# A change to a kernel

A Trainium2 kernel in raw Bass. Each change is traced through the code before it is run; then its result is given, and at the end why.

## The inputs

From the reference program:

~~~python
D_MODEL = 1024
BATCH = 1
SEQ = 512
DEPTH = 2
N_A_LAYERS = DEPTH // 2
N_B_LAYERS = DEPTH - N_A_LAYERS
Q_BLOCK = 128
NEG_INF = -1e30
NORM_EPS = 1e-6
NSA_HEADS = 16
NSA_GROUPS = 4
NSA_HPG = NSA_HEADS // NSA_GROUPS
NSA_DH = 64
CMP_BLOCK = 32
CMP_STRIDE = 16
CMP_HIDDEN = 256
SLC_BLOCK = 64
SLC_TOP = 16
WINDOW = 512
FORCE_SCORE = 1e4
NSA_IN_WIDTH = NSA_HEADS * NSA_DH + 6 * NSA_GROUPS * NSA_DH + 3 * NSA_HEADS
MLA_HEADS = 8
QK_NOPE = 128
QK_ROPE = 64
MLA_V = 128
Q_LORA = 384
KV_LORA = 256
ROPE_THETA = 10000.0
FFN_HIDDEN = -(-8 * D_MODEL // (3 * 256)) * 256
_gather_bg = jax.vmap(jax.vmap(lambda src, idx: src[idx]))
N_MIXERS = 2
N_GDN_LAYERS = (DEPTH + N_MIXERS - 1) // N_MIXERS
N_GLA_LAYERS = DEPTH // N_MIXERS
CHUNK = 64
CONV_K = 4
GDN_HEADS = 8
GDN_DK = 128
GDN_DV = 256
GDN_KEY = GDN_HEADS * GDN_DK
GDN_VAL = GDN_HEADS * GDN_DV
GDN_QKV = 2 * GDN_KEY + GDN_VAL
GDN_IN = GDN_QKV + GDN_VAL + 2 * GDN_HEADS
GLA_HEADS = 4
GLA_DK = 128
GLA_DV = 256
def setup_inputs(seed=0):
    out = dict(first_inputs(seed))
    for name, value in second_inputs(seed + 1).items():
        if name != "x":
            out[name + "_2"] = value
    return out
def setup_inputs(seed=0):
    import zlib
    import numpy as np
    out = dict(_drawn_inputs(seed))
    spreads = {}
    factors = {'a_attn_norm': 3.999,
     'a_q_norm': 8.0,
     'a_kcmp_norm': 8.0,
     'a_kslc_norm': 8.0,
     'a_kwin_norm': 8.0,
     'a_cmp_pos_k': 8.0,
     'a_cmp_pos_v': 5.612,
     'a_cmp_k_b1': 8.0,
     'a_cmp_v_b1': 8.0,
     'kv_norm': 8.0,
     'kv_c_norm': 8.0,
     'kv_k_norm': 8.0,
     'b_attn_norm': 8.0,
     'b_q_a_norm': 8.0,
     'b_q_norm': 8.0,
     'gdn_norm_w_2': 8.0,
     'gla_b_gk_2': 6.682,
     'gla_norm_w_2': 8.0}
    for name, (base, spread) in spreads.items():
        noise = np.random.default_rng([zlib.crc32(name.encode()), seed]).standard_normal(out[name].shape)
        drawn = base * np.exp(spread * noise) if base else spread * noise
        out[name] = jnp.asarray(drawn.astype(out[name].dtype))
    for name, factor in factors.items():
        out[name] = (out[name] * factor).astype(out[name].dtype)
    return out
~~~

## The kernel

This version passes the check below. Parts that the changes do not touch are left out, as marked.

~~~python
from contextlib import ExitStack
import numpy as np
import concourse.bass as bass
from concourse import mybir
P = 128
F32, F32R = mybir.dt.float32, mybir.dt.float32r
ALU = mybir.AluOpType
ACT = mybir.ActivationFunctionType
AX_X = mybir.AxisListType.X
T = 512
D = 1024
TT = T // P
DC = D // P
# ... lines 14 to 23 left out
FFN = 2816
FC = FFN // P
GDN_HEADS, GDN_DK, GDN_DV = 8, 128, 256
GLA_HEADS, GLA_DK, GLA_DV, GLA_RANK = 4, 128, 256, 16
NORM_EPS, LN_EPS, RMS_EPS, L2_EPS = 1e-6, 1e-5, 1e-6, 1e-6
# ... lines 29 to 71 left out
def build_in(nc, io, ctx):
# ... lines 73 to 80 left out
    def S(name):
        if name not in sems:
            sems[name] = nc.alloc_semaphore(name + half[0])
        return sems[name]
    xT = sb("xT", DC, T)
# ... lines 86 to 88 left out
    ident = sb("ident", P)
    ones = sb("ones", P)
    mean_of = sb("mean_of", P)
    var = sb("var", T)
# ... lines 93 to 102 left out
    ps = ctx.enter_context(nc.psum_tensor("ps", [P, 8, 512], F32))
# ... lines 104 to 128 left out
    def V(name, k=0, n=1):
        return vec[:, VEC[name][0] + k:VEC[name][0] + k + n]
# ... lines 131 to 147 left out
    mm = nc.tensor.matmul
    def high(out, src):
        return nc.vector.tensor_copy(out, src)
    def low(out, src, hi, engine=nc.vector):
# ... lines 152 to 157 left out
        mm(out, w_hi, x_hi, start=start, stop=False, skip_group_check=skip_group_check)
        mm(out, w_hi, x_lo, start=False, stop=False, skip_group_check=skip_group_check)
        return mm(out, w_lo, x_hi, start=False, stop=stop, skip_group_check=skip_group_check)
    def split_panel(dve, link, slot, i=0):
# ... lines 162 to 169 left out
    def token_sums(out, squares):
        for t in range(TT):
            for e, sq in enumerate(squares):
                last = mm(out[:, t:t + 1], sq[:, t * P:(t + 1) * P], ones[0:sq.shape[0], 0:1], start=e == 0, stop=e == len(squares) - 1)
        return last
# ... lines 175 to 177 left out
    NJ = CMP_BLOCK
# ... lines 179 to 246 left out
        before = [u for u in range(w) if TURNS[u][2] == TURNS[w][2]]
# ... lines 248 to 299 left out
    def sp_nsa(sp):
# ... lines 301 to 304 left out
        def x_chunk(c):
            sp.dma_start(xT[:, c, :], io["x"][:, c, :]).then_inc(S(f"x{c}_landed"), 16)
# ... lines 307 to 331 left out
    def pe_nsa(pe):
# ... lines 333 to 513 left out
        def values(v):
            pair, pieces = pair_step(v)
            bank = 6 + pair % 2
            if v % PAIR_STEPS == 0:
# ... lines 518 to 523 left out
                rows = slice(pair % 2 * 2 * NJ, (pair % 2 + 1) * 2 * NJ)
# ... lines 525 to 587 left out
    def act_nsa(act):
        def upper_x(c):
            act.wait_ge(S(f"x{c}_landed"), 16)
            nc.scalar.activation(h_hi[:, c, :], xT[:, c, :], ACT.Copy, scale=V("a_attn_norm", c)).then_inc(S("n_x_upper"), 1)
            nc.scalar.activation(n_squares[:, c, :], xT[:, c, :], ACT.Square).then_inc(S("n_x_square"), 1)
        def upper(p):
            slot, i = nsa_slot(p)
            act.wait_ge(landed[slot], (act_panels.done[slot] + i + 1) * 16)
            nc.scalar.copy(hi_ring[slot][:, :, :], ring[slot][:, :, :]).then_inc(S("n_upper"), 1)
# ... lines 597 to 609 left out
        def std(p):
# ... lines 611 to 613 left out
            nc.scalar.activation(at, at, ACT.Sqrt).then_inc(S("n_std"), 1)
        def save_keys(p, t):
            await_turned(act, (p, t))
            br = p - N_KSL
            nc.scalar.activation(kT[:, br * GROUPS:(br + 1) * GROUPS, tok(t)], ps[:, turn_bank((p, t)), :].rearrange("p (g n) -> p g n", g=GROUPS),
                                 ACT.Copy, scale=V(("kslc_norm", "kwin_norm")[br])).then_inc(S("n_read_a"), 1)
# ... lines 620 to 638 left out
        def save_pc(g):
            await_turned(act, ("pc", g))
            nc.scalar.copy(pcT[:, g, :], ps[:, turn_bank(("pc", g)), :]).then_inc(S("n_read_a"), 1)
# ... lines 642 to 645 left out
        nc.scalar.copy(flat2(gate_hi[:, :, :]), gate_w).then_inc(S("n_gate_upper"), 1)
# ... lines 647 to 649 left out
        nc.scalar.copy(gate_rows, ps[0:3 * HEADS, turn_bank("gate_rows"), :]).then_inc(S("n_read_a"), 1)
# ... lines 651 to 653 left out
        nc.scalar.activation(n_rstd, n_rstd, ACT.Sqrt).then_inc(S("n_rstd"), 1)
# ... lines 655 to 701 left out
        nc.scalar.activation(kc_sum, kc_sum, ACT.Sqrt).then_inc(S("n_kcmp_scalar"), 1)
# ... lines 703 to 722 left out
        def turned(v):
# ... lines 724 to 726 left out
            nc.scalar.copy(pT[v % 2][:, :, :], ps[:, 4:6, :]).then_inc(S("n_pT"), 1)
        def upper_out(n):
# ... lines 729 to 731 left out
            rows = slice(n % 4 * 4, n % 4 * 4 + 4)
            nc.scalar.copy(hi_ring[slot][:, rows, :], ring[slot][:, rows, :]).then_inc(S("n_upper"), 1)
        def upper_o(pair):
            act.wait_ge(S("n_valued"), (pair + 1) * PAIR_STEPS)
            nc.scalar.copy(h_hi[:, pair, :], ps[:, 6 + pair % 2, :]).then_inc(S("n_o_upper"), 1)
# ... lines 737 to 761 left out
    def dve_nsa(dve, link):
# ... lines 763 to 799 left out
        nc.vector.tensor_scalar(n_eps, x_sum, NORM_EPS / D, NORM_EPS * NORM_EPS, ALU.mult, ALU.add).then_inc(S("n_read_x"), 1)
        dve.wait_ge(S("n_read_x"), 1)
        nc.vector.tensor_scalar(n_rstd, x_sum, 1.0 / D, NORM_EPS, ALU.mult, ALU.add).then_inc(S("n_rvar"), 1)
        dve.wait_ge(S("n_rstd"), 1)
        nc.vector.reciprocal(n_r, n_rstd).then_inc(S("n_r"), 1)
# ... lines 805 to 843 left out
        def normed(p):
# ... lines 845 to 890 left out
        normed(N_KW)
# ... lines 892 to 894 left out
        normed(N_Q0)
# ... lines 896 to 902 left out
        nc.vector.tensor_scalar(kc_sum, kc_sum, 1.0 / DH, NORM_EPS, ALU.mult, ALU.add).then_inc(S("n_kcmp_vector"), 1)
        dve.wait_ge(S("n_kcmp_scalar"), 2)
        link(nc.vector.reciprocal(kc_sum, kc_sum))
# ... lines 906 to 908 left out
        for half in range(2):
            last = nc.vector.tensor_scalar(by_group(kbd)[:, :, half, :], ps[:, turn_bank("kcmp"), 0:P].rearrange("p (g j) -> p g j", g=GROUPS),
                                           V("kcmp_norm"), mask_k[:, half:half + 1], ALU.mult, ALU.mult)
# ... lines 912 to 918 left out
        normed(N_Q[1])
# ... lines 920 to 928 left out
        normed(N_Q[2])
# ... lines 930 to 951 left out
        def inverse_sums(v):
            dve.wait_ge(S("n_exp"), ops_before(v + 1))
            sums = psum[v % NB][:, 0:2 * len(pair_step(v)[1])]
            nc.vector.reciprocal(sums, sums).then_inc(S("n_inv"), 1)
# ... lines 956 to 965 left out
        def lower_out(n):
            slot, i = nsa_slot(N_OUT + n // 4)
            dve.wait_ge(S("n_upper"), uppers.index(N_OUT) + n + 1)
            rows = slice(n % 4 * 4, n % 4 * 4 + 4)
            low(lo_ring[slot][:, rows, :], ring[slot][:, rows, :], hi_ring[slot][:, rows, :]).then_inc(split[slot] if n % 4 == 3 else S("out_lower"), 1)
# ... lines 971 to 1013 left out
        dve_ffn_start(dve, link, "ffn0", "ffn_norm0", out_ready)
# ... lines 1015 to 1040 left out
    X11, X21, X22, U1, T2, T3, T4 = range(7)
# ... lines 1042 to 1057 left out
    ffn_x = {"ffn0": (late_x[0][1], late_x[1][1]), "ffn1": (upper_half[1], lower_half[1])}
    ffn_x = {f: [part.rearrange("p (k t) -> p k t", k=DC) for part in parts] for f, parts in ffn_x.items()}
    ffn_act = {"ffn0": tiles(late_x[0][0]) + tiles(late_x[1][0]), "ffn1": tiles(upper_half[0]) + tiles(lower_half[0])}
    ffn_act = {f: [six[:, n, :] for n in range(6)] + later for f, later in ffn_act.items()}
    low_of = {"ffn0": {X11: (ahead6, 0), U1: (ahead6, 1), X21: (ahead6, 2), X22: (ahead6, 3), T2: (upper_half, 0), T3: (upper_half, 1), T4: (upper_half, 2)},
              "ffn1": {X11: (all14, 8), U1: (all14, 9), X21: (all14, 10), X22: (all14, 11), T2: (all14, 0), T3: (all14, 1), T4: (all14, 2)}}
    high_of = {"ffn0": {X11: (ahead6, 4), X21: (ahead6, 5), X22: (lower_half, 0), U1: (lower_half, 1), T2: (lower_half, 2), T3: (lower_half, 3), T4: (upper_half, 3)},
               "ffn1": {X11: (all14, 12), X21: (all14, 13), X22: (all14, 3), U1: (all14, 4), T2: (all14, 5), T3: (all14, 6), T4: (all14, 7)}}
    x_plain = {f: [piece(*low_of[f][x])[0] for x in range(7)] for f in low_of}
    x_low = {f: [piece(*low_of[f][x])[1] for x in range(7)] for f in low_of}
    x_high = {f: [piece(*high_of[f][x])[1] for x in range(7)] for f in high_of}
    x_by_halves = {"ffn0": (ahead6[0], 0), "ffn1": (all14[0], 8)}
    def act_parts(f, n):
        hi, lo = [flat2(part[f][(X11, X21)[n // 2]]) for part in (x_high, x_low)]
        cols = slice(n % 2 * T, (n % 2 + 1) * T)
        return hi[:, cols], lo[:, cols]
# ... lines 1074 to 1079 stand in the diff
    GU_SLOTS = {"ffn0": (3, 0, 2), "ffn1": (0, 2, 3)}
    DOWN_SLOTS = {"ffn0": (0, 2, 3, 1), "ffn1": (2, 3, 0, 1)}
    GU_BANKS = [(0, 1), (2, 3), (4, 5)]
    Y_BANK, SUM_BANK = 6, 7
    def gu_slot(f, b):
        return GU_SLOTS[f][b % 3]
    def gu_count(f, slot):
# ... lines 1087 to 1097 left out
    def ffn_split(f, p):
        return sum(gu_slot(f, b) == down_slot(f, p) for b in range(PLAIN_PANELS)) + p // SLOTS
    def nth(b):
        return b - PLAIN_PANELS + 1
    SUM_ORDER = ("s1", "s3", "s2", "s4")
    def summed(name, b):
        return (b - PLAIN_PANELS) * len(SUM_ORDER) + SUM_ORDER.index(name) + 1
    HIGH_ORDER = ("m11", "m12", "m22", "s1", "s3", "s2", "s4")
    def raised(name, b):
        return (b - PLAIN_PANELS) * len(HIGH_ORDER) + HIGH_ORDER.index(name) + 1
    EARLY_LOWS, LATE_LOWS = ("m11", "s1", "m12"), ("s2", "s3", "s4", "m22")
    FIRST_LOWS = [(name, PLAIN_PANELS + later) for name, later in
                  (("m11", 0), ("m12", 0), ("s1", 0), ("s2", 0), ("m11", 1), ("m12", 1), ("s3", 0), ("s4", 0), ("s1", 1), ("m22", 0))]
    LOW_AT = {key: n + 1 for n, key in enumerate(FIRST_LOWS)}
    for panel in range(PLAIN_PANELS + 1, FC):
# ... lines 1113 to 1115 left out
            for name in EARLY_LOWS:
                LOW_AT[name, panel + 1] = len(LOW_AT) + 1
    PRODUCT_AT, OUT_AT, COMBINED_AT = {}, {}, {}
    for panel in range(PLAIN_PANELS - 1, FC):
        for table, names in [(PRODUCT_AT, (("p6", 0), ("p2", 1), ("p7", 0), ("p3", 0), ("p5", 1))), (OUT_AT, (("u2", 0), ("y", 1), ("p5", 1))),
                             (COMBINED_AT, (("c22", 0), ("c11", 1), ("c12", 0)))]:
# ... lines 1122 to 1128 stand in the diff
    FFN_DONE.update({f"top{n}": 16 * sum(b % 3 == n for b in range(PLAIN_PANELS, FC)) for n in range(3)})
    def after(f, name, n):
        return n + (FFN_DONE[name] if f == "ffn1" else 0)
    X_HIGH_ORDER = (X11, X21, X22, U1, T3, T2, T4)
    X_LOW_ORDER = (X11, X21, U1, T2, T3, X22, T4)
    def block_of(ring_part, slot, n):
        return flat2(ring_part[slot][:, :, :])[:, n * BLOCK_COLS:(n + 1) * BLOCK_COLS]
    def weights(f, name, b):
# ... lines 1137 to 1141 left out
        if (b - PLAIN_PANELS) % 2 == 0:
# ... lines 1143 to 1146 left out
    def sp_ffn(sp, f):
        src = io[f"{f}_gate_up_w"]
        for b in range(FC):
            slot, i = gu_slot(f, b), b // 3
            if b < PLAIN_PANELS:
# ... lines 1152 to 1154 left out
            if b < 2 * PLAIN_PANELS:
# ... lines 1156 to 1169 left out
    def act_ffn_start(act, f, gain):
        for c in range(DC):
            act.wait_ge(S("ffn_x_added"), after(f, "x_added", c + 1))
            nc.scalar.activation(ffn_x[f][0][:, c, :], xT[:, c, :], ACT.Copy, scale=V(gain, c)).then_inc(S("ffn_x_upper"), 1)
            if c >= 3:
                act.wait_ge(S("ffn_squares_added"), after(f, "squares_added", c - 2))
            nc.scalar.activation(ffn_square[c % 2] if c else ffn_total, xT[:, c, :], ACT.Square).then_inc(S("ffn_squared"), 1)
    def dve_ffn_start(dve, link, f, gain, out_ready):
        x_hi, x_lo = ffn_x[f]
        for n in range(DC + 1):
            if n < DC:
                out_ready(n)
                nc.vector.tensor_tensor(xT[:, n, :], xT[:, n, :], ps[:, n, :], ALU.add).then_inc(S("ffn_x_added"), 1)
            if n:
                c = n - 1
                dve.wait_ge(S("ffn_x_upper"), after(f, "x_upper", n))
                nc.vector.scalar_tensor_tensor(x_lo[:, c, :], xT[:, c, :], V(gain, c), x_hi[:, c, :].bitcast(F32), ALU.mult, ALU.subtract)\
                    .then_inc(S("ffn_x_split"), 1)
            if n >= 2:
                dve.wait_ge(S("ffn_squared"), after(f, "squared", n))
                if n > 2:
                    dve.wait_ge(S("ffn_squares_added"), after(f, "squares_added", n - 2))
                nc.vector.tensor_tensor(ffn_total, ffn_total, ffn_square[(n - 1) % 2], ALU.add).then_inc(S("ffn_squares_added"), 1)
            if n == 4:
                dve.wait_ge(S("ffn_x_added"), after(f, "x_added", 4))
                dve.sem_inc(S("ffn_pair_free"))
                dve.sem_inc(S("ffn_pair_free"))
            if n == 6:
                dve.wait_ge(S("ffn_x_added"), after(f, "x_added", 6))
# ... lines 1199 to 1201 left out
    def pe_ffn(pe, f):
        x_hi, x_lo = ffn_x[f]
        def plain(b):
            slot = gu_slot(f, b)
            w_hi, w_lo = split_ready(pe, slot, b // 3)
            pe.wait_ge(S("ffn_pair_free"), after(f, "pair_free", b + 1))
            for up in range(2):
                for k in range(DC):
                    if b == 0 and not up:
                        pe.wait_ge(S("ffn_x_split"), after(f, "x_split", k + 1))
                    last = mm3(ps[:, GU_BANKS[b][up], :], (w_hi[:, up * DC + k, :], w_lo[:, up * DC + k, :]), (x_hi[:, k, :], x_lo[:, k, :]), k == 0, k == DC - 1)
# ... lines 1213 to 1219 stand in the diff
            pe.wait_ge(S("ffn_low"), after(f, "low", LOW_AT[name, b]))
            if b == PLAIN_PANELS:
                pe.wait_ge(S("ffn_x_low"), after(f, "x_low", X_LOW_ORDER.index(x) + 1))
            for k in range(KQ):
                rows = slice(k * P, (k + 1) * P)
                last = mm3(ps[:, bank, 0:HT], (w_hi[:, rows], w_lo[:, rows]), (x_high[f][x][:, k, :], x_low[f][x][:, k, :]), begins and k == 0, k == KQ - 1,
                           skip_group_check=not begins)
            return last
        def first(b):
            pe.wait_ge(S("ffn_pair_free"), after(f, "pair_free", b + 1))
            product(b, "m11", X11, GU_BANKS[b % 3][0], True)
        def second(b):
            if nth(b) > 1:
                pe.wait_ge(S("ffn_moved_out"), after(f, "moved_out", OUT_AT["y", b - 1]))
            product(b, "m12", X21, Y_BANK, True).then_inc(S("ffn_product"), 1)
# ... lines 1235 to 1242 left out
        def third(b):
            pe.wait_ge(S("ffn_moved_out"), after(f, "moved_out", OUT_AT["p5", b]))
            product(b, "s4", X22, GU_BANKS[b % 3][1], False).then_inc(S("ffn_product"), 1)
# ... lines 1246 to 1272 left out
        for b in range(PLAIN_PANELS):
            plain(b)
        first(PLAIN_PANELS)
        second(PLAIN_PANELS)
        fifth(PLAIN_PANELS)
        for b in range(PLAIN_PANELS, FC - 1):
# ... lines 1279 to 1287 left out
        pe.wait_ge(S("ffn_pair_free"), after(f, "pair_free", PLAIN_PANELS + FC - 2))
        down_first(SUM_BANK, 2)
# ... lines 1290 to 1294 left out
        pe.wait_ge(S("ffn_pair_free"), after(f, "pair_free", PLAIN_PANELS + FC - 1))
# ... lines 1296 to 1299 left out
        pe.wait_ge(S("ffn_pair_free"), after(f, "pair_free", PLAIN_PANELS + FC))
# ... lines 1301 to 1307 left out
        for b in range(PLAIN_PANELS):
# ... lines 1309 to 1311 left out
    def act_ffn(act, f):
        def raise_x(x):
            if x in (X11, X21, X22):
                act.wait_ge(S("ffn_normed"), after(f, "normed", KQ if x == X11 else DC))
            else:
                act.wait_ge(S("ffn_x_summed"), after(f, "x_summed", (T3, U1, T2, T4).index(x) + 1))
            nc.scalar.activation(x_high[f][x], x_plain[f][x], ACT.Copy, scale=-1.0 if x == T2 else 1.0).then_inc(S("ffn_x_high"), 1)
        def raise_w(b, *names):
            for name in names:
# ... lines 1321 to 1324 left out
                else:
                    act.wait_ge(S("ffn_sum"), after(f, "sum", summed(name, b)))
                plain, _, hi = weights(f, name, b)
                nc.scalar.copy(hi, plain).then_inc(S("ffn_high"), 1)
        def silu(b):
            if b < PLAIN_PANELS:
                act.wait_ge(S("ffn_scaled"), after(f, "scaled", b + 1))
# ... lines 1332 to 1334 left out
        def u2_out(b):
            act.wait_ge(S("ffn_product"), after(f, "product", PRODUCT_AT["p6", b]))
            nc.scalar.copy(ffn_u2, ps[:, GU_BANKS[b % 3][0], 0:HT]).then_inc(S("ffn_moved_out"), 1)
        def y_out(b):
            act.wait_ge(S("ffn_product"), after(f, "product", PRODUCT_AT["p2", b]))
            if nth(b) > 1:
                act.wait_ge(S("ffn_combined"), after(f, "combined", COMBINED_AT["c11", b - 1]))
            nc.scalar.copy(ffn_y, ps[:, Y_BANK, 0:HT]).then_inc(S("ffn_moved_out"), 1)
        def p5_out(b):
            act.wait_ge(S("ffn_product"), after(f, "product", PRODUCT_AT["p5", b]))
            if nth(b) > 1:
# ... lines 1346 to 1352 stand in the diff
        b = PLAIN_PANELS
        for x in (X11, X21, X22):
            raise_x(x)
        raise_w(b, "m11", "m12", "m22")
        silu(0)
        for x in (U1, T3, T2, T4):
            raise_x(x)
        raise_w(b, "s1", "s3", "s2", "s4")
        silu(1)
        raise_w(b + 1, "m11", "m12")
        y_out(b)
        raise_w(b + 1, "m22", "s1", "s3", "s2")
# ... lines 1365 to 1367 left out
        for b in range(PLAIN_PANELS, FC):
# ... lines 1369 to 1375 left out
            silu(b)
            if b + 2 < FC:
                raise_w(b + 2, "s4")
            if b + 1 < FC:
                p5_out(b + 1)
        ffn_passed(f, act_panels)
# ... lines 1382 to 1397 stand in the diff
                dve.wait_ge(S("ffn_x_summed"), after(f, "x_summed", earlier))
            nc.vector.tensor_tensor(flat2(x_plain[f][out]), flat2(a), flat2(b), op).then_inc(S("ffn_x_summed"), 1)
        def lower_x(*pieces):
            for x in pieces:
                dve.wait_ge(S("ffn_x_high"), after(f, "x_high", X_HIGH_ORDER.index(x) + 1))
                out, plain, hi = [flat2(part[f][x]) for part in (x_low, x_plain, x_high)]
                if x == T2:
                    last = nc.vector.scalar_tensor_tensor(out, plain, -1.0, hi.bitcast(F32), ALU.mult, ALU.subtract)
                else:
                    last = low(out, plain, hi)
                last.then_inc(S("ffn_x_low"), 1)
        def gate_scaled(b):
# ... lines 1410 to 1415 stand in the diff
            link(nc.vector.tensor_tensor(ffn_silu[b % 2], ffn_silu[b % 2], var[:], ALU.mult))
            panel_done(dve, dve_panels, gu_slot(f, b), b // 3)
            nc.vector.scalar_tensor_tensor(ffn_act[f][b], ps[:, GU_BANKS[b][1], :], -1.0, ffn_silu[b % 2], ALU.mult, ALU.mult).then_inc(S("ffn_pair_free"), 1)
        def add_w(b, *names):
            plain = {name: weights(f, name, b)[0] for name in HIGH_ORDER}
            m21 = plain["s3"]
            for name in names:
                if name == "s1":
                    top_landed(dve, f, b)
                    bottom_landed(dve, dve_panels, f, b)
                    if b == PLAIN_PANELS:
# ... lines 1427 to 1432 left out
                elif name == "s2":
                    if nth(b) > 2:
                        dve.wait_ge(S("ffn_product"), after(f, "product", PRODUCT_AT["p6", b - 2]))
                    dve.wait_ge(S("ffn_sum"), after(f, "sum", summed("s1", b)))
                    last = nc.vector.tensor_tensor(plain["s2"], plain["s1"], plain["m11"], ALU.add)
                else:
                    if nth(b) > 2:
                        dve.wait_ge(S("ffn_product"), after(f, "product", PRODUCT_AT["p3", b - 2]))
                    dve.wait_ge(S("ffn_sum"), after(f, "sum", summed("s2", b)))
# ... lines 1442 to 1448 left out
        def c11(b):
            dve.wait_ge(S("ffn_pair_free"), after(f, "pair_free", PLAIN_PANELS + b - 1))
            dve.wait_ge(S("ffn_moved_out"), after(f, "moved_out", OUT_AT["y", b]))
            nc.vector.tensor_tensor(ffn_silu[b % 2][:, 0:HT], ps[:, GU_BANKS[b % 3][0], 0:HT], ffn_y, ALU.add).then_inc(S("ffn_combined"), 1)
        def c22(b):
            dve.wait_ge(S("ffn_pair_free"), after(f, "pair_free", PLAIN_PANELS + b))
# ... lines 1455 to 1473 left out
                last = high(act_parts(f, p % 2 * 2 + kk)[0], ffn_act[f][2 * p + kk])
            link(last)
            for kk in kks:
                hi, lo = act_parts(f, p % 2 * 2 + kk)
                low(lo, ffn_act[f][2 * p + kk], hi).then_inc(S("ffn_act_split"), 1)
        b = PLAIN_PANELS
        scale()
        for c in range(DC):
            norm(c)
        gate_scaled(0)
        dve.wait_ge(S("ffn_normed"), after(f, "normed", DC))
        xs = x_plain[f]
        x_sum(T3, xs[X22], xs[U1], ALU.subtract, 0)
        x_sum(U1, xs[X11], xs[U1], ALU.subtract, 0)
        x_sum(T2, xs[X22], xs[U1], ALU.add, 2)
        add_w(b, "s1", "s3")
        x_sum(T4, xs[T2], xs[X21], ALU.subtract, 3)
        add_w(b, "s2", "s4")
        gate_scaled(1)
        lower_x(X11)
        lower_w(b, "m11")
        plain_act(0)
        lower_x(X21)
# ... lines 1497 to 1501 left out
        gate_scaled(2)
# ... lines 1503 to 1510 left out
        lower_x(X22)
# ... lines 1512 to 1516 left out
        for b in range(PLAIN_PANELS, FC):
            if b == PLAIN_PANELS:
# ... lines 1519 to 1521 left out
            if b > PLAIN_PANELS:
# ... lines 1523 to 1527 left out
            if b > PLAIN_PANELS:
# ... lines 1529 to 1557 left out
    def dve_ffn_add(dve, f, n):
# ... lines 1559 to 1562 left out
        nc.vector.tensor_tensor(xT[:, n, :], xT[:, n, :], ps[:, n, :], ALU.subtract).then_inc(S("ffn_added"), 1)
# ... lines 1564 to 1610 left out
    def mla_pieces(p):
        if p < LAT_PANELS:
            for k in range(2):
                at = k * (LQ + LKV)
                yield slice(at, at + LQ), V("b_attn_norm", 2 * p + k)
                yield slice(at + LQ, at + LQ + LKV), V("kv_norm", 2 * p + k)
        elif p <= P_V:
            for k in range(KVC):
                yield slice(k * 1024, (k + 1) * 1024), V("kv_c_norm", k)
        else:
            for k in range(QLC):
                yield slice(k * T, (k + 1) * T), V("b_q_a_norm", k)
# ... lines 1623 to 1659 left out
    def pe_mla(pe):
# ... lines 1661 to 1681 left out
        def turn_kv(t):
            pe.wait_ge(S("m_zkv_out"), t + 1)
            for c in range(KVC):
                last = nc.tensor.transpose(ps[:, 2 * t + 1, c * P:(c + 1) * P], zst[:, t, LQ + c * P:LQ + (c + 1) * P], ident[:])
# ... lines 1686 to 1831 left out
    def act_mla(act):
# ... lines 1833 to 1839 left out
        def upper_x(c):
            act.wait_ge(S("ffn_added"), after("ffn0", "added", c + 1))
            nc.scalar.copy(h_hi[:, c, :], xT[:, c, :]).then_inc(S("m_x_upper"), 1)
# ... lines 1843 to 1852 left out
        for t in range(TT):
            act.wait_ge(S("m_zq"), t + 1)
            nc.scalar.copy(zst[:, t, 0:LQ], ps[:, 2 * t, 0:LQ]).then_inc(S("m_zq_out"), 1)
        for t in range(TT):
            act.wait_ge(S("m_kv_turned"), t + 1)
            nc.scalar.copy(h_hi[:, QLC:QLC + KVC, tokens(t)], ps[:, 2 * t + 1, 0:KV_LORA].rearrange("p (c n) -> p c n", c=KVC)).then_inc(S("m_kv_upper"), 1)
        def upper_q(t):
            act.wait_ge(S("m_q_turned"), t + 1)
            nc.scalar.copy(h_hi[:, 0:QLC, tokens(t)], ps[:, 2 * t, 0:LQ].rearrange("p (c n) -> p c n", c=QLC)).then_inc(S("m_q_upper"), 1)
# ... lines 1862 to 1866 left out
        nc.scalar.activation(lat_std[:, :, :], lat_std[:, :, :], ACT.Sqrt).then_inc(S("m_lat_std"), 1)
# ... lines 1868 to 1872 left out
        def key_std(j):
# ... lines 1874 to 1876 left out
            nc.scalar.activation(at, at, ACT.Sqrt).then_inc(S("m_k_std"), 1)
# ... lines 1878 to 1914 left out
        for n in range(Q_FIRST, UNITS_M):
# ... lines 1916 to 1918 left out
            nc.scalar.copy(staging[m % 4], ps[:, 2 * (n % TT) + 1, :]).then_inc(S("m_q_out"), 1)
# ... lines 1920 to 1932 left out
        def turned(v):
# ... lines 1934 to 1937 left out
            nc.scalar.copy(mpT[v % 2][:, :, 0:n], ps[:, 4:6, 0:n]).then_inc(S("m_pT"), 1)
        def upper_o(v):
            pair, t, n = m_step(v)
            act.wait_ge(S("m_valued"), v + 1)
            nc.scalar.copy(o_parts(pair)[0][:, :, tokens(t)], ps[:, 6 + v % 2, 0:SPAN].rearrange("p (h n) -> p h n", h=2)).then_inc(S("m_o_upper"), 1)
        def upper_out(n):
# ... lines 1944 to 1946 left out
            rows = slice(n % 4 * 4, n % 4 * 4 + 4)
            nc.scalar.copy(hi_ring[slot][:, rows, :], ring[slot][:, rows, :]).then_inc(S("m_out_upper"), 1)
# ... lines 1949 to 1958 left out
    def query_std(act, b):
        act.wait_ge(S("m_q_var"), b + 1)
        at = q_inv[:, :, b * TT:(b + 1) * TT]
        nc.scalar.activation(at, at, ACT.Sqrt).then_inc(S("m_q_std"), 1)
    def dve_mla_tail(dve, link):
# ... lines 1964 to 1970 left out
        def lower_x(c):
            dve.wait_ge(S("m_x_upper"), c + 1)
            low(h_lo[:, c, :], xT[:, c, :], h_hi[:, c, :]).then_inc(S("m_x_split"), 1)
        return lower, lower_x
    def dve_mla(dve, link, lower):
# ... lines 1976 to 2016 left out
        nc.vector.reciprocal(lat_inv[:, :, :], lat_std[:, :, :]).then_inc(S("m_lat_inv"), 1)
# ... lines 2018 to 2128 left out
        def lower_out(n):
            slot, i = mla_slot(P_OUT + n // 4)
            dve.wait_ge(S("m_out_upper"), n + 1)
            rows = slice(n % 4 * 4, n % 4 * 4 + 4)
            low(lo_ring[slot][:, rows, :], ring[slot][:, rows, :], hi_ring[slot][:, rows, :]).then_inc(split[slot] if n % 4 == 3 else S("out_lower"), 1)
# ... lines 2134 to 2160 left out
    def pool_mla(pool):
        for c in range(DC):
            pool.wait_ge(S("ffn_added"), after("ffn0", "added", c + 1))
            if c == 0:
                nc.gpsimd.tensor_tensor(x_squares, xT[:, 0, :], xT[:, 0, :], ALU.mult).then_inc(S("m_x_step"), 1)
                continue
            nc.gpsimd.tensor_tensor(x_square, xT[:, c, :], xT[:, c, :], ALU.mult).then_inc(S("m_x_step"), 1)
# ... lines 2168 to 2177 left out
    HALF = P // 2
# ... lines 2179 to 2201 left out
    halves = [slice(0, HALF), slice(HALF, P)]
# ... lines 2203 to 2254 left out
    def act_gdn_early(act):
        def upper(slot):
            act.wait_ge(landed[slot], (act_panels.done[slot] + 1) * 16)
            nc.scalar.copy(hi_ring[slot][:, :, :], ring[slot][:, :, :]).then_inc(S("g_early_upper"), 1)
        upper(2)
        for c in range(DC):
            act.wait_ge(S("ffn_added"), after("ffn1", "added", c + 1))
            nc.scalar.copy(h_hi[:, c, :], xT[:, c, :]).then_inc(S("g_x_upper"), 1)
        upper(3)
    def dve_gdn_early(dve, link):
        dve.wait_ge(S("g_early_upper"), 1)
        low(lo_ring[2][:, :, :], ring[2][:, :, :], hi_ring[2][:, :, :]).then_inc(split[2], 1)
        for c in range(DC + 1):
            if c < DC:
                dve_ffn_add(dve, "ffn1", c)
            if c:
                dve.wait_ge(S("g_x_upper"), c)
                low(h_lo[:, c - 1, :], xT[:, c - 1, :], h_hi[:, c - 1, :]).then_inc(S("ffn_x_split"), 1)
# ... lines 2273 to 2277 left out
    def pe_gdn_early(pe):
        w_hi, w_lo = split_ready(pe, 1, 0)
        pe.wait_ge(S("ffn_added"), after("ffn1", "added", PROJ_BANK + 1))
        for k in range(DC - 1):
            pe.wait_ge(S("ffn_x_split"), after("ffn1", "x_split", DC + k + 1))
# ... lines 2283 to 2296 left out
    def pe_gdn(pe):
# ... lines 2298 to 2342 left out
        def q_sums(h):
            pe.wait_ge(S("g_sq"), h + 1)
            token_sums(ps[:, 4, 0:TT], [q_sq]).then_inc(S("g_ss"), 1)
# ... lines 2346 to 2557 left out
        project(0, 2, 0, DC, first=True)
# ... lines 2559 to 2565 left out
        project(0, 3, 3, DC, first=True)
# ... lines 2567 to 2577 left out
    def act_gdn(act):
# ... lines 2579 to 2587 left out
        def upper(slot, h):
            act.wait_ge(landed[slot], (h + act_panels.done[slot] + 1) * 16)
            nc.scalar.copy(flat2(hi_ring[slot][:, :, :]), flat2(ring[slot][:, :, :])).then_inc(S(f"g_high{slot}"), 1)
        def scale_x():
            for c in range(DC):
                act.wait_ge(S("ln_centred"), c + 1)
                nc.scalar.activation(xT[:, c, :], xT[:, c, :], ACT.Copy, scale=DEEP_ALPHA).then_inc(S("g_xscaled"), 1)
# ... lines 2595 to 2606 left out
        def chain(i, h, first=False):
# ... lines 2608 to 2615 left out
            for l in range(1, LEVELS):
                act.wait_ge(S("g_xt"), i * (LEVELS - 1) + l)
                if l == 1:
                    b = XR_BANKS[l - 1][0]
                    nc.scalar.copy(in_pairs(R), ps[:, b:b + 2, 0:2 * P].rearrange("p a (t c) -> p a t c", t=2)[:, :, :, HALF:P]).then_inc(S("g_x"), 1)
                elif l < LEVELS - 2:
                    b = XR_BANKS[l - 1][0]
                    nc.scalar.copy(XR[:, :, :].rearrange("p (a t) c -> p a (t c)", a=2), ps[:, b:b + 2, 0:2 * P]).then_inc(S("g_x"), 1)
                elif l == LEVELS - 2:
                    nc.scalar.copy(in_pairs(X), by_quadrant(XR_BANKS[l - 1])).then_inc(S("g_x"), 1)
                else:
                    nc.scalar.copy(X1[:, :, :], ps[:, X1_BANK, 0:2 * HALF].rearrange("p (t c) -> p t c", t=2)).then_inc(S("g_x"), 1)
# ... lines 2628 to 2662 left out
            def root(a):
                act.wait_ge(S("g_ovar"), i + a + 1)
                nc.scalar.activation(o_rs[:, 2 * a:2 * a + 2], o_rs[:, 2 * a:2 * a + 2], ACT.Sqrt).then_inc(S("g_ostd"), 1)
            def y_upper(a):
                act.wait_ge(S("g_yT"), i + a + 1)
                for e in range(VC):
                    nc.scalar.activation(y_hi[:, e, a * 2 * P:(a + 1) * 2 * P], y_turned(e, a), ACT.Copy, scale=V("gdn_norm", e)).then_inc(S("g_yupper"), 1)
# ... lines 2670 to 2676 left out
            if h is None:
# ... lines 2678 to 2680 left out
                nc.scalar.activation(ln_b0_scaled, V("ln_b0", 0, DC), ACT.Copy, scale=DEEP_ALPHA).then_inc(S("ln0_bias_scaled"), 1)
                act.wait_ge(landed[1], (act_panels.done[1] + GH + 1) * 16)
                nc.scalar.copy(flat2(hi_ring[1][:, :, :]), flat2(ring[1][:, :, :])).then_inc(S("l_first_upper"), 1)
                return
            act.wait_ge(S("g_ovar"), i + 1)
            nc.scalar.activation(o_rs, o_rs, ACT.Sqrt).then_inc(S("g_ostd"), 1)
            act.wait_ge(S("g_yT"), i + 1)
            for e in range(VC):
                nc.scalar.activation(y_hi[:, e, :], ps[:, YT_BANK[e], :], ACT.Copy, scale=V("gdn_norm", e)).then_inc(S("g_yupper"), 1)
# ... lines 2690 to 2694 left out
        nc.scalar.copy(ba_rows, ps[0:BA_ROWS, 0, :]).then_inc(S("g_ba_saved"), 1)
# ... lines 2696 to 2698 left out
        nc.scalar.activation(exp_a[:, :], V("a_log", 0, GH), ACT.Exp).then_inc(S("g_ze"), 1)
# ... lines 2700 to 2714 left out
    def dve_gdn(dve, link):
# ... lines 2716 to 2772 left out
        def add(p, n, slot=GOUT, nth=None):
# ... lines 2774 to 2777 left out
            nc.vector.tensor_tensor(xT[:, n, :], xT[:, n, :], ps[:, PROJ_BANK + n % 2, :], ALU.add).then_inc(S("g_added"), 1)
        LAST_ADDS = (0, 2, 4, 5, 7, 8, 10, 12)
        def chain(i, p, h):
# ... lines 2781 to 2802 left out
            def out_split(a):
                cols = slice(a * 2 * P, (a + 1) * 2 * P)
                for e in range(VC):
                    dve.wait_ge(S("g_yupper"), i * VC + a * VC + e + 1)
                    nc.vector.scalar_tensor_tensor(y_lo[:, e, cols], y_turned(e, a), V("gdn_norm", e), y_hi[:, e, cols].bitcast(F32), ALU.mult, ALU.subtract)                        .then_inc(S("g_ysplit"), 1)
# ... lines 2808 to 2828 left out
            nc.vector.tensor_tensor(A[:, :, :], A[:, :, :], spread4(ident[:, :]), ALU.add).then_inc(S("g_q0"), 1)
# ... lines 2830 to 2947 left out
    def act_ln(act, j, bias, added, base, parts=None):
        for c in range(DC):
            act.wait_ge(S(added), base + c + 1)
            nc.scalar.activation(hT[:, c, :], xT[:, c, :], ACT.Square).then_inc(S("ln_squared"), 1)
        act.wait_ge(S("ln_var"), j + 1)
        nc.scalar.activation(ln_std, ln_std, ACT.Sqrt).then_inc(S("ln_std"), 1)
        for c in range(DC):
            act.wait_ge(S("ln_scaled"), j * DC + c + 1)
            if parts:
                nc.scalar.activation(h_hi[:, c, :], xT[:, c, :], ACT.Identity, bias=V(bias, c)).then_inc(S(parts), 1)
            else:
                nc.scalar.activation(xT[:, c, :], xT[:, c, :], ACT.Identity, bias=V(bias, c)).then_inc(S("ln_done"), 1)
# ... lines 2960 to 2981 left out
    def act_out_means(act, slot):
        for e in range(2):
            rows = slice(e * DC, (e + 1) * DC)
            nc.scalar.activation(hi_ring[slot][:, rows, :], ring[slot][:, rows, :], ACT.Copy, scale=-1.0 / D, accum_out=ln_out_mean[:, e:e + 1]).then_inc(S("ln_out_mean"), 1)
    def act_mean(act, j, bank):
        act.wait_ge(S("ln_mean"), j + 1)
        nc.scalar.copy(ln_total, ps[:, bank, :]).then_inc(S("ln_mean_saved"), 1)
    def pool_total(pool, j):
        for n in range(1, DC):
            if n == 1:
                nc.gpsimd.tensor_tensor(ln_total, xT[:, 0, :], xT[:, 1, :], ALU.add).then_inc(S("ln_total"), 1)
            else:
                pool.wait_ge(S("ln_total"), j * (DC - 1) + n - 1)
                nc.gpsimd.tensor_tensor(ln_total, ln_total, xT[:, n, :], ALU.add).then_inc(S("ln_total"), 1)
    def act_out_upper(act, j, slot, done):
        for e in range(2):
            rows = slice(e * DC, (e + 1) * DC)
            act.wait_ge(S("ln_out_mean"), j * 2 + e + 1)
            nc.scalar.activation(hi_ring[slot][:, rows, :], ring[slot][:, rows, :], ACT.Identity, bias=ln_out_mean[:, e:e + 1]).then_inc(S(done), 1)
    def dve_out_lower(rows, e, slot):
        return nc.vector.scalar_tensor_tensor(lo_ring[slot][:, rows, :], ring[slot][:, rows, :], ln_out_mean[:, e:e + 1], hi_ring[slot][:, rows, :].bitcast(F32), ALU.add, ALU.subtract)
    def dve_ln_centre(dve, j, c):
        dve.wait_ge(S("ln_mean_saved"), j + 1)
        nc.vector.tensor_tensor(xT[:, c, :], xT[:, c, :], ln_total, ALU.subtract).then_inc(S("ln_centred"), 1)
# ... lines 3006 to 3012 left out
    def dve_ln(dve, j, gain, bias=None, parts=None, meanwhile=None):
# ... lines 3014 to 3018 left out
        nc.vector.reciprocal(ln_std, ln_std).then_inc(S("ln_rstd"), 1)
        dve.wait_ge(S("ln_spread"), j + 1)
        LAG = 1
        for c in range(DC + LAG):
            if c < DC:
                nc.vector.scalar_tensor_tensor(xT[:, c, :], xT[:, c, :], V(gain, c), ps[:, LN_SPREAD, :], ALU.mult, ALU.mult).then_inc(S("ln_scaled"), 1)
# ... lines 3025 to 3146 left out
        def by_tokens(slot, h, t, bank=PROJ_BANK, k0=0, k1=DC):
# ... lines 3148 to 3313 left out
    def act_gla(act):
# ... lines 3315 to 3319 left out
        def save_k(h):
            panel_done(act, act_panels, 1, h)
            nc.scalar.copy(l_kn, ps[:, PROJ_BANK + 1, :]).then_inc(S("l_qk"), 1)
        def upper(slot, h):
            act.wait_ge(landed[slot], (h + act_panels.done[slot] + 1) * 16)
            nc.scalar.copy(flat2(hi_ring[slot][:, :, :]), flat2(ring[slot][:, :, :])).then_inc(S(f"l_high{slot}"), 1)
# ... lines 3326 to 3333 left out
        def save_v(h, pair):
# ... lines 3335 to 3338 left out
            nc.scalar.copy(l_v[:, 2 * pair:2 * pair + 2, :], ps[:, PROJ_BANK + pair, :].rearrange("p (t e) -> p t e", t=2)).then_inc(S("l_v"), 1)
# ... lines 3340 to 3356 left out
        def chain(i, h):
# ... lines 3358 to 3396 left out
            nc.scalar.copy(l_A[halves[0], :, halves[1]], ps[halves[0], LEVEL_BANK[6], 0:TT * HALF].rearrange("p (t c) -> p t c", t=TT)).then_inc(S("l_cross"), 1)
# ... lines 3398 to 3400 left out
            nc.scalar.copy(l_kdT[:, :, :], ps[:, 7, :].rearrange("p (t d) -> p t d", t=TT)).then_inc(S("l_kdT"), 1)
# ... lines 3402 to 3406 left out
            for t in range(TT):
                act.wait_ge(S("l_o"), i * TT + t + 1)
                nc.scalar.activation(l_y[:, t, :], last_out(t) if h is None else l_out(t), ACT.Square, accum_out=l_ss[:, t:t + 1]).then_inc(S("l_osum"), 1)
                if h is None and t % 2:
                    act.wait_ge(S("l_ovar"), i + t // 2 + 1)
                    nc.scalar.activation(l_rs[:, t - 1:t + 1], l_rs[:, t - 1:t + 1], ACT.Sqrt).then_inc(S("l_ostd"), 1)
            if h is None:
                for a in range(2):
                    act.wait_ge(S("l_yT"), i + a + 1)
                    for e in range(VC):
                        nc.scalar.activation(l_yhi[:, e, a * 2 * P:(a + 1) * 2 * P], turned(e, a), ACT.Copy, scale=V("gla_norm", e)).then_inc(S("l_yupper"), 1)
                return
            act.wait_ge(S("l_ovar"), i + 1)
            nc.scalar.activation(l_rs, l_rs, ACT.Sqrt).then_inc(S("l_ostd"), 1)
# ... lines 3421 to 3424 left out
            for e in range(VC):
                nc.scalar.activation(l_yhi[:, e, :], ps[:, TURNED[e], :], ACT.Copy, scale=V("gla_norm", e)).then_inc(S("l_yupper"), 1)
# ... lines 3427 to 3435 left out
        for c in range(DC):
            nc.scalar.activation(xT[:, c, :], xT[:, c, :], ACT.Identity, scale=DEEP_ALPHA, bias=ln_b0_scaled[:, c:c + 1]).then_inc(S("l_xscaled"), 1)
        act.wait_ge(S("l_low"), 1)
        nc.scalar.copy(lowT_hi[0:2 * GLA_RANK, :], ps[0:2 * GLA_RANK, 7, :]).then_inc(S("l_lowT"), 1)
# ... lines 3440 to 3454 left out
    def dve_gla(dve, link):
# ... lines 3456 to 3475 left out
        def exponent(i, l):
# ... lines 3477 to 3481 left out
            nc.vector.tensor_tensor(pairs(l_exp[l % 2]), pairs(l_b), mid.broadcast_to([P, T >> (l + 1), 2 << l]), ALU.subtract).then_inc(S("l_ex"), 1)
# ... lines 3483 to 3490 left out
        def add(p, n):
# ... lines 3492 to 3495 left out
            nc.vector.tensor_tensor(xT[:, n, :], xT[:, n, :], ps[:, PROJ_BANK + n % 2, :], ALU.add).then_inc(S("l_added"), 1)
# ... lines 3497 to 3666 left out
    with nc.Block() as block:
# ... lines 3668 to 3675 left out
        def _(act):
            act.dma_start(vec[:, :], io["vec"]).then_inc(S("vec_landed"), 16)
            act.dma_start(ident[:, :], io["c_ident"]).then_inc(S("const_landed"), 16)
# ... lines 3679 to 3688 left out
        def _(dve):
            link = Steps(dve, S("dve_step"))
            nc.vector.memset(mean_of[:, :], 1.0 / D)
            nc.vector.memset(ones[:, :], 1.0).then_inc(S("ones_set"), 1)
# ... lines 3693 to 3797 left out
    before = p[:, None] <= p[None, :]
# ... lines 3799 to 3811 left out
def pack(a):
# ... lines 3813 to 3825 left out
    for l in range(2):
        gu, down = a["ffn_w_gate_up"][l], a["ffn_w_down"][l]
        gate, up = [proj_panels(np.ascontiguousarray(m)).reshape(-1, P, 2, DC * P) for m in (gu[:, :FFN], gu[:, FFN:])]
        gate, up = [m.transpose(0, 2, 1, 3).reshape(FC, P, DC * P) for m in (gate, up)]
# ... lines 3830 to 3867 left out
    up = np.concatenate([twice(a["gla_w_gk_up_2"][0], 0), np.zeros((P - 2 * GLA_RANK, 512), np.float32)])
# ... lines 3869 to 3898 left out
~~~

## The check

Each version is built for the chip and then run in the instruction-level simulator with its race detector on. The run must end, and the outputs must be finite and agree with the reference within bounds. A version can fail by a data race, a semaphore race, a deadlock, NaN or inf, wrong values, a read of memory that it has not written, or a refusal by the build. The simulator fills memory that was never written with NaN and refuses most reads of bytes that still belong to an earlier tile.

## Change 1, to the kernel above

~~~diff
--- before.py
+++ after.py
@@ -1074,6 +1074,8 @@
     def first_parts(f):
         return first_hi, late_sums[1][:, 0, :]
     ffn_total, ffn_square = six[:, 1, :], [six[:, 2 + n, :] for n in range(2)]
+    ffn_rstd = ffn_square[0][:, 0:TT]
+    SPREAD_AT = 1
     FFN_DOWN = FC // 2
     PLAIN_PANELS = 3
     SUMS_SLOT = 1
@@ -1122,7 +1124,7 @@
             for name, ahead in names:
                 if PLAIN_PANELS <= panel + ahead < FC:
                     table[name, panel + ahead] = len(table) + 1
-    FFN_DONE = {"x_added": DC, "x_upper": DC, "squared": DC, "squares_added": DC - 1, "x_split": DC, "var": 1, "std": 1, "summed": 1, "scaled": PLAIN_PANELS,
+    FFN_DONE = {"x_added": DC, "x_upper": DC, "squared": DC, "squares_added": DC - 1, "x_split": DC, "var": 1, "std": 1, "summed": 1, "rstd": 1, "spread": 1, "rows": 1, "scaled": PLAIN_PANELS,
                 "silu": FC, "gate": PLAIN_PANELS, "pair_free": PLAIN_PANELS + FC, "act_split": FC, "down": DC - 1, "added": DC,
                 "third_high": 1, "normed": DC, "x_summed": 4, "x_high": 7, "x_low": 7, "sum": (FC - PLAIN_PANELS) * len(SUM_ORDER),
                 "high": (FC - PLAIN_PANELS) * len(HIGH_ORDER), "low": len(LOW_AT), "product": len(PRODUCT_AT), "moved_out": len(OUT_AT), "combined": len(COMBINED_AT)}
@@ -1213,7 +1215,12 @@
                     if b == 0 and not up and k == KQ:
                         pe.wait_ge(S("ffn_x_added"), after(f, "x_added", DC))
                         pe.wait_ge(S("ffn_squares_added"), after(f, "squares_added", DC - 1))
-                        mm(ps[:, SUM_BANK, :], ones[:], ffn_total, start=True, stop=True).then_inc(S("ffn_summed"), 1)
+                        token_sums(ps[:, SUM_BANK, 0:TT], [ffn_total]).then_inc(S("ffn_summed"), 1)
+                    if b == 0 and up and k == SPREAD_AT:
+                        pe.wait_ge(S("ffn_rstd"), after(f, "rstd", 1))
+                        for t in range(TT):
+                            spread = nc.tensor.transpose(ps[:, SUM_BANK, t * P:(t + 1) * P], ffn_rstd[:, t:t + 1].broadcast_to([P, P]), ident[:])
+                        spread.then_inc(S("ffn_spread"), 1)
                 last.then_inc(used[slot] if up else S("ffn_gate"), 1)
         def product(b, name, x, bank, begins):
             _, w_lo, w_hi = weights(f, name, b)
@@ -1346,7 +1353,9 @@
                 act.wait_ge(S("ffn_combined"), after(f, "combined", COMBINED_AT["c22", b - 1]))
             nc.scalar.copy(ffn_p5, ps[:, GU_BANKS[b % 3][1], 0:HT]).then_inc(S("ffn_moved_out"), 1)
         act.wait_ge(S("ffn_var"), after(f, "var", 1))
-        nc.scalar.activation(var[:], var[:], ACT.Sqrt).then_inc(S("ffn_std"), 1)
+        nc.scalar.activation(ffn_rstd, ffn_rstd, ACT.Sqrt).then_inc(S("ffn_std"), 1)
+        act.wait_ge(S("ffn_spread"), after(f, "spread", 1))
+        nc.scalar.copy(var[:], ps[:, SUM_BANK, :]).then_inc(S("ffn_rows"), 1)
         third = gu_slot(f, 2)
         act.wait_ge(landed[third], (act_panels.done[third] + 1) * 16)
         nc.scalar.copy(hi_ring[third][:, :, :], ring[third][:, :, :]).then_inc(S("ffn_third_high"), 1)
@@ -1382,16 +1391,17 @@
     def dve_ffn(dve, link, f, ahead=False):
         def scale():
             dve.wait_ge(S("ffn_summed"), after(f, "summed", 1))
-            nc.vector.tensor_scalar(var[:], ps[:, SUM_BANK, :], 1.0 / D, NORM_EPS, ALU.mult, ALU.add).then_inc(S("ffn_var"), 1)
+            nc.vector.tensor_scalar(ffn_rstd, ps[:, SUM_BANK, 0:TT], 1.0 / D, NORM_EPS, ALU.mult, ALU.add).then_inc(S("ffn_var"), 1)
             dve.wait_ge(S("ffn_std"), after(f, "std", 1))
-            link(nc.vector.reciprocal(var[:], var[:]))
+            nc.vector.reciprocal(ffn_rstd, ffn_rstd).then_inc(S("ffn_rstd"), 1)
+            dve.wait_ge(S("ffn_spread"), after(f, "spread", 1))
         def halves(a):
             return a.rearrange("p (h t) -> p h t", h=2)
         def norm(c):
             whole, at = x_by_halves[f]
             by_piece = whole[:, at * KQ * HT:(at + 4) * KQ * HT].rearrange("p (a k t) -> p a k t", a=4, k=KQ)
             out = by_piece[:, 0:2, c, :] if c < KQ else by_piece[:, 2:4, c - KQ, :]
-            nc.vector.scalar_tensor_tensor(out, halves(xT[:, c, :]), V(("ffn_norm0", "ffn_norm1")[f == "ffn1"], c), halves(var[:]), ALU.mult, ALU.mult)\
+            nc.vector.scalar_tensor_tensor(out, halves(xT[:, c, :]), V(("ffn_norm0", "ffn_norm1")[f == "ffn1"], c), halves(ps[:, SUM_BANK, :]), ALU.mult, ALU.mult)\
                 .then_inc(S("ffn_normed"), 1)
         def x_sum(out, a, b, op, earlier):
             if earlier:
@@ -1410,6 +1420,8 @@
             if b >= 2:
                 dve.wait_ge(S("ffn_pair_free"), after(f, "pair_free", PLAIN_PANELS + b - 1))
             dve.wait_ge(S("ffn_gate"), after(f, "gate", b + 1))
+            if b == 0:
+                dve.wait_ge(S("ffn_rows"), after(f, "rows", 1))
             nc.vector.tensor_tensor(ffn_silu[b % 2], ps[:, GU_BANKS[b][0], :], var[:], ALU.mult).then_inc(S("ffn_scaled"), 1)
         def plain_act(b):
             dve.wait_ge(S("ffn_silu"), after(f, "silu", b + 1))
~~~

### Trace

1. Hunks in order.
 - Names: `ffn_rstd = ffn_square[0][:, 0:TT]`, which is `six[:, 2, 0:4]`, and `SPREAD_AT = 1`.
 - `FFN_DONE` gains `rstd`, `spread` and `rows`, each 1.
 - `plain(0)` on PE: the ones-by-`ffn_total` matmul into bank 7 becomes `token_sums` into `ps[:, 7, 0:4]`. At `up == 1, k == 1`, PE waits `ffn_rstd`, then runs four transposes into bank 7 and increments `ffn_spread`.
 - ACT: Sqrt now on `ffn_rstd`. It then waits `ffn_spread`, copies bank 7 to `var` and increments `ffn_rows`.
 - DVE `scale`: variance and reciprocal on `[P, 4]`, then a wait on `ffn_spread`. `norm` reads bank 7 instead of `var`.
 - DVE `gate_scaled(0)`: waits `ffn_rows`.

2. Does `ffn_rstd` overwrite a live square? ACT puts square c into `ffn_square[c % 2]` for c = 1..7, so slot 0 holds c = 2, 4, 6. The last read of slot 0 is the DVE add at n = 7. The add at n = 8 reads slot 1 and is the seventh `ffn_squares_added`. PE waits `after(f, "squares_added", DC - 1)`, 7 for ffn0 and 14 for ffn1, before `token_sums`. DVE writes `ffn_rstd` only after `ffn_summed`. Every earlier access is therefore complete.

3. Is it overwritten too early? `ffn_act[f]` starts with six[:, 0] to six[:, 5], so `ffn_act[f][2]` contains `ffn_rstd`. It is written by DVE in `plain_act(2)`. DVE has by then passed `ffn_spread`, which the last transpose raises. The Trainium skill states that matmuls complete in program order, so one increment on the fourth transpose covers all four reads. `ffn_total` is six[:, 1], written next by `plain_act(1)`; `ffn_summed` already released it.

4. Do the numbers mean the same? `token_sums` gives, for t = 0..3, `out[:, t]` = `sq[:, t*128:(t+1)*128]`.T times a column of ones: token p of block t lands at partition p, column t. With one list entry each matmul has start and stop both true. The later starts clear the bank's written bits but not its data, and no group is left accumulating, so columns 0..3 hold four sums. `tensor_scalar` forms sum/1024 + eps, ACT takes the root and DVE the reciprocal. The transpose input is column t repeated over 128 columns, so `out[j, p]` = rstd of token t*128 + p for every j. Four outputs fill columns 0..511, the layout that `var` used to have.

5. Operands. Each transpose is 128 by 128 fp32 into one bank, with a step-0 source along the free dimension only; partitions still come from dim 0. `norm` takes xT from SBUF, a pointer scalar, and bank 7 as its single PSUM tensor. The Trainium skill forbids two PSUM tensor inputs in one VectorE instruction. That applies to `gate_scaled`, where `ps[:, GU_BANKS[b][0], :]` is already one, but there the other operand stays `var[:]` in SBUF. `halves` only splits 512 into 2 by 256. The step closes as legal; the definitions of `six` and its dtype are left out.

6. Does the mid-group insertion damage `plain(0)`? At up = 1, k = 1 the open group is in bank `GU_BANKS[0][1]` = 1. The transposes start in bank 7, and the clearing region is one bank. Bank 1's bits are untouched. The result is named `spread`, so `last` still carries `used[slot]`.

7. Bank 7 order, first half. DVE's residual add reads bank 7 at n = 7; PE waits `x_added` 8 before `token_sums`. DVE then reads columns 0..3, raising `ffn_var`; ACT waits it and raises `ffn_std`; DVE waits that and raises `ffn_rstd`; PE waits that before the transposes. The variance read is finished before PE overwrites.

8. Could these waits form a cycle? PE reaches `token_sums` at gate k = 4 and increments `ffn_summed`. It then needs `ffn_rstd`, which needs DVE and ACT only: ACT's printed opening wait is `ffn_var`, DVE's `scale` opens on `ffn_summed`. PE sends `ffn_spread` before finishing the up half. ACT then copies and raises `ffn_rows`. DVE asks for rows only at `gate_scaled(0)`, after eight norms, and ACT needs nothing from those norms before the copy. `ffn_gate` for b = 0 precedes the spread on PE. No cycle.

9. Counts on the second pass: `after("ffn1", "rstd", 1)` is 2, likewise spread and rows, and each is incremented once per FFN. The new keys are present in `FFN_DONE`, so no lookup fails. Each semaphore has one incrementing engine. The total number of semaphores cannot be formed because many names are in omitted lines; three more are needed.

10. `var` changes writer. ACT writes it after `ffn_spread`. Earlier DVE readers in ffn0, such as the multiply in `plain_act`, precede the ffn1 `ffn_var` that ACT waits. Readers in this FFN start at `gate_scaled(0)` behind `ffn_rows`; panels 1 and 2 and all `plain_act` calls follow on DVE. `norm` no longer reads it.

11. Could PE overwrite bank 7 while it is still being read? `plain(1)` and `plain(2)` use banks 2 to 5. A later product waits `ffn_low` and, at the first Strassen panel, `ffn_x_low`. DVE issues `lower_x(X11)` after all norms and `gate_scaled(0)`. The former also comes after DVE's own wait on `ffn_normed` for all DC norms, so the norm reads are complete. The ACT copy is covered by `ffn_rows`. Even a product in bank 7 would be late enough.

12. What about ACT's copy against DVE's `norm(0)`? Both are released by `ffn_spread` and both read bank 7; nothing orders them. They are two reads, so no byte is written and no value race exists in memory. The Trainium skill warns, however, that a ScalarE read and a VectorE read of one bank and quadrant at once collide on the chip. This is a genuine hardware hazard. Whether the simulator's detector treats reading pairs as a bank conflict is not settled by the printed lines. This suspicion stays open as the main risk.

13. The lost `link` on the reciprocal: the next DVE reader of that result would be none, since `norm` reads PSUM after `ffn_spread`, which itself depends on `ffn_rstd`. Closed.

14. Weighing: arithmetic, lifetimes, counts and the wait graph hold. The riskiest new access is the paired read of bank 7 by `nc.scalar.copy(var[:], ps[:, SUM_BANK, :])` and `norm`. Against earlier writers it is closed by the `ffn_spread` waits, and against later ones by the `ffn_rows` wait for the copy and by the waits of step 11 for the norms. Among themselves the two are only reads, which a memory race check would not count. A pass is forecast, with a bank conflict as the leading alternative and the semaphore budget a smaller one.

Verdict before the run: it passes the check (chance of passing: 72 in 100).

### Result

The version failed with a data race.

~~~text
PsumBankConflict: PSUM bank conflict (core 0): Activation READ(ps) and the earlier DVE READ(ps) both use PSUM bank 7, partitions 0-31, and nothing orders them: the earlier instruction is DVE instruction #586 and engine Activation is only synchronized with DVE instructions through #578.
Prior Instruction I-3227 : DVE TensorScalarPtr out=[dt.float32@late_sb_set+11008:[[22400, 128], [1024, 2], [1, 256]]] in=[dt.float32@xT_sb_set+3584:[[4096, 128], [1, 512]], dt.float32@vec_sb_set+15:[[265, 128], [1, 1]], dt.float32@ps_set+3584:[[4096, 128], [1, 512]]] op0=AluOpType.mult reverse0=False op1=AluOpType.mult reverse1=False apply_transpose=False is_tensor_scalar_addr=False is_scalar_tensor_tensor=True is_tensor_tensor_scan=False negate_second_output=False  update:S[ffn_normed]++1
Current Instruction I-979 : ACT TensorCopy wait:S[ffn_spread]>=1 out=[dt.float32@var_sb_set:[[512, 128], [1, 512]]] in=[dt.float32@ps_set+3584:[[4096, 128], [1, 512]]]  update:S[ffn_rows]++1
~~~

## Trying a fix

Step 12 found this pair: DVE instruction #586 is a `norm` read of bank 7, I-979 ACT's copy to `var`; ACT knows DVE only through #578. Repair can order the two reads; waiting on `ffn_rows` before all norms does so without touching the copy.

~~~diff
--- before.py
+++ after.py
@@ -1395,5 +1395,5 @@
             dve.wait_ge(S("ffn_std"), after(f, "std", 1))
             nc.vector.reciprocal(ffn_rstd, ffn_rstd).then_inc(S("ffn_rstd"), 1)
-            dve.wait_ge(S("ffn_spread"), after(f, "spread", 1))
+            dve.wait_ge(S("ffn_rows"), after(f, "rows", 1))
         def halves(a):
             return a.rearrange("p (h t) -> p h t", h=2)
~~~

`ffn_rows` rises when ACT's copy ends, so every norm reads bank 7 afterwards, in both passes. ACT's copy needs only `ffn_spread`, so no cycle forms, and PE's transposes stay ordered before DVE through ACT. The later rows wait in `gate_scaled(0)` becomes redundant and harmless. No semaphore or space is added. What remains is a fault in left-out lines, such as another user of `var`, the six slots or bank 7. Chance of passing: 86 in 100.

The patched version passed the check.

The pass confirms that with `ffn_rows` awaited in `scale`, ACT's copy ends before `norm(0)` starts; it was not run on a chip. This cures the fault and keeps the spread and the norms' PSUM reads. It gives up the overlap of the copy with the norms. The forecast rightly calls the wait in `gate_scaled(0)` redundant; the pass does not test its removal. The printed code shows no second place to mend.

## Why change 1 failed

The rule that decides the case is on the Trainium skill's PSUM page: two engines may not access one bank and quadrant at once, reads against reads included. Before the change DVE alone read the token sums in bank 7, when it wrote `var`, and the norms read `var` in SBUF.

The skill measured a ScalarE read together with a VectorE read raising the error, with mostly wrong read data, so overlapping reads could do both on a chip. This kernel was not run there.

The trace in hindsight. Step 12 found the pair and the missing order, and said: "They are two reads, so no byte is written and no value race exists in memory." It left the detector's treatment open, and step 14 turned that into "only reads, which a memory race check would not count". That was assumed. The result counts the bank conflict as a data race, and the skill that step 12 cited counts reads against reads as a hazard, so the finding should have weighed towards a failure.

Step 12 named `norm(0)`; in the failing version all eight norms are unordered with the copy, and the reported input offset 3584 = 7 × 512 in `xT` makes the reported one `norm(7)`.

The counts in steps 2 and 9 hold: seven `squares_added` for ffn0 and fourteen for ffn1, and one and then two for each of the three new semaphores. The semaphore budget raised in step 9 did not bite: the patched version keeps the same three new semaphores.

To carry over. When a change makes ScalarE and VectorE both read one PSUM bank in the same quadrant, look for waits, direct or through another engine, that order one read after the other. Without them it is a bank conflict even though neither writes.
